# A change to a kernel

A Trainium2 kernel in raw Bass. Each change is traced through the code before it is run; then its result is given, and at the end why.

## The inputs

From the reference program:

~~~python
D_MODEL = 1024
BATCH = 1
SEQ = 512
DEPTH = 2
RET_HEADS = 4
RET_QK_DIM = D_MODEL // RET_HEADS
RET_V_DIM = 2 * RET_QK_DIM
RET_QK_W = RET_HEADS * RET_QK_DIM
RET_V_W = RET_HEADS * RET_V_DIM
RET_CHUNK = 128
ROPE_BASE = 10000.0
SB_HEADS = 16
SB_DIM = 64
SB_W = SB_HEADS * SB_DIM
SB_BLOCK = 128
D_FF = 4 * D_MODEL
N_MOD = 6
EPS = 1e-6
GN_EPS = 1e-5
IN_SPLITS = (RET_QK_W, RET_QK_W, RET_V_W, RET_V_W, SB_W, SB_W, SB_W, D_MODEL, D_MODEL)
IN_W = sum(IN_SPLITS)
kernel_name = "hybrid_retention_stickbreaking_gated_block"
_drawn_inputs = setup_inputs
def setup_inputs(seed: int = 0) -> dict:
    key = jax.random.key(seed)
    ks = jax.random.split(key, 16)
    f32 = jnp.float32
    def w(k, shape, fan_in):
        return jax.random.normal(k, shape, f32) * (fan_in ** -0.5)
    def gain(k, shape):
        return 1.0 + 0.02 * jax.random.normal(k, shape, f32)
    return {
        "x": jax.random.normal(ks[0], (BATCH, SEQ, D_MODEL), f32),
        "c": jax.random.normal(ks[1], (BATCH, D_MODEL), f32),
        "norm_mix_g": gain(ks[2], (DEPTH, D_MODEL)),
        "w_in": w(ks[3], (DEPTH, D_MODEL, IN_W), D_MODEL),
        "w_ret_out": w(ks[4], (DEPTH, RET_V_W, D_MODEL), RET_V_W),
        "w_sb_out": w(ks[5], (DEPTH, SB_W, D_MODEL), SB_W),
        "w_mix_out": w(ks[6], (DEPTH, D_MODEL, D_MODEL), D_MODEL),
        "norm_mlp_g": gain(ks[7], (DEPTH, D_MODEL)),
        "w_up": w(ks[8], (DEPTH, D_MODEL, D_FF), D_MODEL),
        "w_down": w(ks[9], (DEPTH, D_FF, D_MODEL), D_FF),
        "w_ada": w(ks[10], (DEPTH, D_MODEL, N_MOD * D_MODEL), D_MODEL),
        "b_ada": 0.02 * jax.random.normal(ks[11], (DEPTH, N_MOD * D_MODEL), f32),
        "final_g": gain(ks[12], (D_MODEL,)),
    }
def setup_inputs(seed=0):
    import zlib
    import numpy as np
    out = dict(_drawn_inputs(seed))
    spreads = {}
    factors = {'norm_mix_g': 3.283, 'norm_mlp_g': 2.876, 'final_g': 2.878}
    for name, (base, spread) in spreads.items():
        noise = np.random.default_rng([zlib.crc32(name.encode()), seed]).standard_normal(out[name].shape)
        drawn = base * np.exp(spread * noise) if base else spread * noise
        out[name] = __import__('jax').numpy.asarray(drawn.astype(out[name].dtype))
    for name, factor in factors.items():
        out[name] = (out[name] * factor).astype(out[name].dtype)
    return out
~~~

## The kernel

This version passes the check below. Parts that the changes do not touch are left out, as marked.

~~~python
import math
from contextlib import ExitStack
import numpy as np
import concourse.bass as bass
from concourse import mybir
P = 128
D = 1024
SEQ = 512
DEPTH = 2
KT = D // P
TB = SEQ // P
UNIT = 256
# ... lines 13 to 16 left out
D_FF = 4096
QUARTERS = D_FF // D
# ... lines 19 to 30 left out
MIX = SB_OUT + 4
MLP = MIX + 4
# ... lines 33 to 48 left out
OFF = [0, 512, 1024, 896]
WID = [SEQ - P * j for j in range(TB)]
# ... lines 51 to 53 left out
HALVES = (slice(0, HALF), slice(HALF, SEQ))
NORM_STEPS = 2 * KT
# ... lines 56 to 58 left out
RET_UNITS = 6
KH = KT // 2
WHOLE = slice(0, KT)
K_HALVES = (slice(0, KH), slice(KH, KT))
# ... lines 63 to 75 stand in the diff
    layer, at = divmod(2 * pair + unit, LAYER_UNITS)
    return layer * (LAYER_UNITS - SEVENS) + sum(not is_seven(n) for n in range(at))
def low_order(layer):
    order, pair = [], layer * LAYER_PAIRS
    for unit in range(LAYER_UNITS):
# ... lines 81 to 84 left out
class Chain:
    def __init__(self, eng, sem):
        self.eng, self.sem, self.base, self.count = eng, sem, 0, 0
    def mark(self, ins):
        ins.then_inc(self.sem, 1)
# ... lines 90 to 95 left out
def hybrid_trunk(nc, x, c, norm_mix_g, w_in, w_ret_out, w_sb_out, w_mix_out, norm_mlp_g,
# ... lines 97 to 102 left out
    with ctx:
        def sb(name, shape, dt=f32):
            return ctx.enter_context(nc.sbuf_tensor(name, shape, dt))
        def sem(name):
            return ctx.enter_context(nc.semaphore(name))
        x_T = sb("x_T", [P, KT, SEQ])
        h_hi = sb("h_hi", [P, KT, SEQ], f32r)
        h_lo = sb("h_lo", [P, KT, SEQ], f32r)
        y_base = nc.sbuf_base
        y_hi = sb("y_hi", [P, KT, SEQ], f32r)
        y_lo = sb("y_lo", [P, KT, SEQ], f32r)
# ... lines 114 to 132 left out
        wx_hi, wx_lo = (nc.alloc_sbuf_tensor_at(name, [P, 3, PAIRS, P], f32r, offset=ya_base + 4 * 3 * PAIRS * P * i)
# ... lines 134 to 143 left out
        before = sb("before", [P, P + 1])
# ... lines 145 to 205 left out
        def raw_block(s):
            return w_raw[:, s, :, :].rearrange("p k n -> p (k n)").rearrange("p (i q n) -> p q i n", i=PAIRS, q=4)
        A11, A21, A12, A22 = range(4)
        proj = ctx.enter_context(nc.psum_tensor("proj", [P, 2, SEQ], f32))
        att = ctx.enter_context(nc.psum_tensor("att", [P, 6, SEQ], f32))
# ... lines 211 to 214 left out
        def chain_bank(q):
            return att[:, q % 2, 0:HALF]
        FIRST_TILE, FIFTH = att[:, 2, :], att[:, 3, 0:HALF]
# ... lines 218 to 226 stand in the diff
            return att[:, 2 + g % 2, 0:HALF]
        def tail_late(j):
            return att[:, TAIL_BANKS[j], 0:HALF]
        def turned_out(t, half):
            return att[:, (2, 0)[t - 1] + half, :] if t in (1, 2) else proj[:, half, :]
# ... lines 232 to 268 left out
        x_normed, h_half, h_ready = sem("x_normed"), sem("h_half"), sem("h_ready")
# ... lines 270 to 282 left out
        u_ready, u_half, u_split = sem("u_ready"), sem("u_half"), sem("u_split")
# ... lines 284 to 286 left out
        h_summed, t_made, t_half, t_ready = sem("h_summed"), sem("t_made"), sem("t_half"), sem("t_ready")
        b12_copied, tu_made, tu_half, tu_ready = sem("b12_copied"), sem("tu_made"), sem("tu_half"), sem("tu_ready")
        x_added = sem("x_added")
        sums_made, seven_hi, seven_lo, sums_lo = (
            sem("sums_made"), sem("seven_hi"), sem("seven_lo"), sem("sums_lo"))
        made = [None] + [sem(f"made{n}") for n in range(1, 8)]
        first_copied, sixth_copied, fifth_copied = sem("first_copied"), sem("sixth_copied"), sem("fifth_copied")
        u_relued = sem("u_relued")
# ... lines 295 to 299 left out
        block = ctx.enter_context(nc.Block())
# ... lines 301 to 367 left out
        def _(pool):
# ... lines 369 to 388 left out
            def seven_low(layer, unit):
# ... lines 390 to 393 left out
                for k in range(0, KT, 2):
                    ins = pool.tensor_tensor(w_lo[:, 2 * s, k:k + 2, :], w_raw[:, s, k:k + 2, 0:P],
                                             w_hi[:, 2 * s, k:k + 2, :], ALU.subtract)
                ins.then_inc(seven_lo, 1)
                pool.wait_ge(seven_hi, 5 * q + 2)
                for i in range(0, PAIRS, 2):
                    ins = pool.tensor_tensor(wx_lo[:, 0, i:i + 2, :], second[:, i:i + 2, :],
                                             wx_hi[:, 0, i:i + 2, :], ALU.subtract)
                ins.then_inc(seven_lo, 1)
                pool.wait_ge(seven_hi, 5 * q + 3)
                for i in range(0, PAIRS, 2):
                    ins = pool.tensor_tensor(w_lo[:, 2 * s + 1, 2 * i:2 * i + 4:2, :], third[:, i:i + 2, :],
                                             w_hi[:, 2 * s + 1, 2 * i:2 * i + 4:2, :], ALU.subtract)
                ins.then_inc(seven_lo, 1)
                pool.wait_ge(seven_hi, 5 * q + 4)
                pool.wait_ge(sums_made, 4 * q + 4)
                for k in range(1, KT, 4):
                    ins = pool.tensor_tensor(w_lo[:, 2 * s + 1, k:k + 3:2, :], w_raw[:, s, k:k + 3:2, P:2 * P],
                                             w_hi[:, 2 * s + 1, k:k + 3:2, :], ALU.subtract)
                ins.then_inc(lo_ready, 4)
            for layer in range(DEPTH):
                for unit, j, ks in low_order(layer):
# ... lines 416 to 422 left out
                    for k in range(ks.start, ks.stop, 2):
                        ins = pool.tensor_tensor(w_lo[:, slot, k:k + 2, :], w_raw[:, s, k:k + 2, P * j:P * (j + 1)],
                                                 w_hi[:, slot, k:k + 2, :], ALU.subtract)
                    ins.then_inc(lo_ready, (ks.stop - ks.start) // KH)
        @block.scalar
        def _(act):
# ... lines 429 to 443 left out
            for k in range(KT):
                if k % 2:
                    act.wait_ge(x_turned, k + 1)
                    act.activation(x_T[:, k, :], att[:, k % 6, :], ACT.Copy).then_inc(x_ready, 1)
# ... lines 448 to 451 left out
            def split_weights(pair, unit, j, part_of=None):
                s = unit % 2
                if part_of != 1:
                    act.wait_ge(raw_in[s], 16 * (pair + unit // 2 + 1))
                ks = slice(0, KT) if part_of is None else slice(KT // 2 * part_of, KT // 2 * (part_of + 1))
                ins = act.activation(w_hi[:, 2 * s + j, ks, :], w_raw[:, s, ks, P * j:P * (j + 1)], ACT.Copy)
                if part_of != 0:
                    ins.then_inc(hi_ready, 2)
            def split_half(pair, unit, j, kh):
# ... lines 461 to 463 left out
                act.activation(w_hi[:, 2 * s + j, ks, :], w_raw[:, s, ks, P * j:P * (j + 1)],
                               ACT.Copy).then_inc(hi_ready, 1)
            def seven_split(layer, f, j, which):
                s, slot = j % 2, 2 * (j % 2)
                q = seven(layer, f, j)
                if which == 0:
                    act.wait_ge(raw_in[s], 16 * (layer * LAYER_PAIRS + 4 * f + (MLP + j) // 2 + 1))
                    ins = act.activation(w_hi[:, slot, :, :], w_raw[:, s, :, 0:P], ACT.Copy)
                elif which == 1:
                    act.wait_ge(sums_made, 4 * q + 2)
                    ins = act.activation(wx_hi[:, 0, :, :], raw_block(s)[:, A21, :, :], ACT.Copy)
                elif which == 2:
# ... lines 476 to 482 stand in the diff
            def products(pair, unit, j):
                act.wait_ge(proj_done, 2 * plain(pair, unit) + j + 1)
            def added(pair, unit, half):
# ... lines 486 to 491 left out
            def copy_rows(i):
                act.wait_ge(rows_done, i + 1)
                cols = P * FIRST_PIECES[i][2]
                act.activation(row_sum[:, i % 2, 0:cols], att[:, 4 + i % 2, 0:cols], ACT.Copy).then_inc(rows_copied, 1)
# ... lines 496 to 531 left out
            def high_half(n, g):
# ... lines 533 to 535 left out
                act.wait_ge(x_normed, NORM_STEPS * n + g + 1)
# ... lines 537 to 578 left out
            def copy_ada(layer, i, batch):
                act.wait_ge(ada_added, 6 * layer + 3 * i + batch + 1)
                act.activation(ada_rows[:, :], att[:, ADA_BANK, 0:UNIT], ACT.Copy).then_inc(ada_copied, 1)
            def sigmoid(dst, src):
                ins = act.activation(dst, src, ACT.Sigmoid)
                act.preload_act_table_set(EXP_LN)
                return ins
            for layer in range(DEPTH):
# ... lines 587 to 689 left out
                def head_pair_out(n, tile):
                    act.wait_ge(sb_done, n + 1)
                    act.activation(y_hi[:, tile, :], att[:, SB_OUT_BANK:SB_OUT_BANK + 1, :], ACT.Copy).then_inc(sb_half, 1)
# ... lines 693 to 704 left out
                def group(pair, g, at, last):
                    n = 8 * layer + 2 * g
                    logs(n)
                    for half in range(2):
                        act.wait_ge(gate_used, 8 * layer + 2 * g + half + 1)
                        products(pair, at, half)
                        act.activation(gate_t, proj[:, half, :], ACT.Sigmoid).then_inc(bank_free[half], 1)
# ... lines 712 to 730 left out
                    if last:
                        products(pair, at + 2, 0)
                        act.activation(sg[:, 2, :], proj[:, 0, :], ACT.Sigmoid).then_inc(bank_free[0], 1)
                        split_weights(pair, at + 4, 0)
                        products(pair, at + 2, 1)
                        act.activation(sg[:, 3, :], proj[:, 1, :], ACT.Sigmoid).then_inc(bank_free[1], 1)
# ... lines 737 to 757 left out
                for m in range(4):
                    for half in range(2):
                        act.wait_ge(merged_sum, KT * layer + 2 * m + half + 1)
                        act.activation(h_hi[:, 2 * m + half, :], merged_t[:, half, :], ACT.Copy).then_inc(merged_half, 1)
# ... lines 762 to 769 left out
                def split_t(which):
                    act.wait_ge(t_made, 4 * layer + which + 1)
                    act.activation(t_hi[:, which, :, :], t_sum[:, which, :, :], ACT.Copy).then_inc(t_half, 1)
                def split_tu(f, which):
                    n = (QUARTERS - 1) * layer + f
                    act.wait_ge(tu_made, 4 * PAIRS * n + 4 * (PAIRS - 1) + which + 1)
                    act.activation(tu_hi[which], tu_sum[which], ACT.Copy).then_inc(tu_half, 1)
                def high_u(f, k):
                    act.wait_ge(u_ready, KT * (4 * layer + f) + k + 1)
                    if k % 2 == 0 and f < QUARTERS - 1:
                        act.activation(tu_sum[T3][:, k // 2, :], u_bank(0)[:, HALF:SEQ], ACT.Copy).then_inc(b12_copied, 1)
                    act.activation(y_hi[:, k, :], u_bank(k), ACT.Copy).then_inc(u_half, 1)
                def relu_second(q):
                    act.wait_ge(made[4], q + 1)
                    act.wait_ge(joined_22, q + 1)
# ... lines 785 to 791 stand in the diff
                        elif which in (0, 4):
                            split_weights(pair, MLP + j + 1, which // 4)
# ... lines 794 to 800 stand in the diff
                    act.wait_ge(made[1], q + 1)
                    if q > 0:
                        act.wait_ge(joined_11, q)
                    act.activation(relu_t[:, 0, 0:HALF], chain_bank(q), ACT.Copy).then_inc(first_copied, 1)
                    act.wait_ge(made[5], q + 1)
                    if q > 0:
                        act.wait_ge(joined_22, q)
                    act.activation(fifth, FIFTH, ACT.Copy).then_inc(fifth_copied, 1)
                    ahead(1)
                    ahead(2)
                    if after_up:
                        relu_second(q - 1)
                    elif after_seven:
                        act.wait_ge(made[4], q)
                    ahead(4)
                    act.wait_ge(made[6], q + 1)
                    if q > 0:
                        act.wait_ge(joined_12, q)
                    act.activation(relu_t[:, 0, HALF:SEQ], chain_bank(q), ACT.Copy).then_inc(sixth_copied, 1)
                    if after_up:
                        high_u(f, 2 * j - 1)
                    act.wait_ge(made[3], q + 1)
                    ahead(3)
                    if up:
                        act.wait_ge(joined_11, q + 1)
                        act.wait_ge(joined_12, q + 1)
# ... lines 827 to 833 stand in the diff
                            k = 2 * m + half
# ... lines 835 to 862 stand in the diff
                    split_tu(f, T2)
                    seven_split(layer, f, DOWN + 1, 3)
                    split_tu(f, T3)
                    split_tu(f, T4)
                    for d in (1, 2, 3):
                        seven_unit(pair, f, DOWN + d)
                def last_down(pair, f):
                    q = seven(layer, f, DOWN - 1)
                    high_u(f, KT - 2)
                    act.wait_ge(made[7], q + 1)
                    split_weights(pair, MLP + DOWN + 1, 0)
# ... lines 874 to 899 left out
        def _(pe):
# ... lines 901 to 940 left out
            def first_products(ks, js=(0, 1)):
                for j in js:
# ... lines 943 to 945 left out
                    for k in ks:
                        if j == js[0]:
                            pe.wait_ge(h_ready, 2 * (k + 1))
# ... lines 949 to 1154 left out
            for layer in range(DEPTH):
# ... lines 1156 to 1274 left out
                for m in range(6):
                    hi, lo, unit = (y_hi, y_lo, SB_OUT + m) if m < 4 else (h_hi, h_lo, SB_OUT + m)
                    tile_ready = {0: lambda k: pe.wait_ge(sb_ready, 8 * layer + k + 2),
                                  4: lambda k: pe.wait_ge(merged_ready, KT * layer + k + 1)}.get(m)
# ... lines 1279 to 1281 left out
                def half_product(n, w, at, rows, bank, begins, ends):
# ... lines 1283 to 1286 left out
                    last.then_inc(made[n], 1)
# ... lines 1288 to 1298 left out
                def tile_read(f, j, tile):
                    if j < DOWN:
                        pe.wait_ge(u_ready, KT * (4 * layer + f) + 2 * j + tile + 1)
                    else:
                        pe.wait_ge(x_added, 2 * (DOWN_SEVENS * layer + DOWN_RANK[8 * f + j]) + tile + 1)
# ... lines 1304 to 1310 stand in the diff
                    wait_t(f, j, T4)
                    pe.wait_ge(lo_ready, 8 * pair + 4 * (MLP + j) + 4 + LO_CREDIT)
                    pe.wait_ge(joined_22, q + 1)
                    half_product(4, wide, in_slot(2 * s + 1, 1), t_block(j < DOWN, T4), chain_bank(q), False, True)
# ... lines 1315 to 1339 stand in the diff
                    pe.wait_ge(first_copied, q + 1)
                    half_product(6, wx, in_extra(1), t_block(up, T2), chain_bank(q), False, False)
                    pe.wait_ge(fifth_copied, q + 1)
# ... lines 1343 to 1351 stand in the diff
                    pe.wait_ge(sixth_copied, q + 1)
                    pe.wait_ge(seven_lo, 3 * q + 3)
                    half_product(7, wide, in_slot(2 * s + 1, 0), t_block(up, T3), chain_bank(q), False, False)
                def quarter(pair, f):
# ... lines 1356 to 1365 stand in the diff
                            continue
                        for half in range(2):
# ... lines 1368 to 1374 stand in the diff
                if layer < DEPTH - 1:
                    tail_units(2 * layer + 2, first + 4 * (QUARTERS - 1), MLP + 6, y_hi, y_lo, at_layer)
                else:
                    final_unit(first + 4 * (QUARTERS - 1), MLP + 7, y_hi, y_lo, at_layer)
            n = 2 * DEPTH
            for k in range(KT):
                if k == KT // 2:
                    final_mean_square(1, at_layer)
                for t in (2, 3):
                    if t == 3 and k % 4 == 0:
                        pe.wait_ge(*((y_stored_dve, 1) if k == 0 else (y_stored, 1)))
                    if k >= 6:
                        pe.wait_ge(x_normed, NORM_STEPS * n + k + 3)
# ... lines 1388 to 1391 left out
        def _(dve):
# ... lines 1393 to 1424 left out
            def weigh_rows(acc, raw, done):
                own.link(dve.tensor_scalar(acc, raw[:, 0, :], c_act[:, 0:1], None, ALU.mult))
                for k in range(1, KT):
                    ins = dve.scalar_tensor_tensor(acc, raw[:, k, :], c_act[:, k:k + 1], acc, ALU.mult, ALU.add)
                    if k < KT - 1:
                        own.link(ins)
                    else:
                        ins.then_inc(done, 1)
# ... lines 1433 to 1439 left out
            def take_first(i):
# ... lines 1441 to 1443 left out
                if which == 0:
                    ins = dve.tensor_tensor(n_shift[:, cols], att[:, 1, cols], mod[:, cols], ALU.add)
                else:
                    scale = slice(KT + tile, KT + tile + n)
                    own.link(dve.scalar_tensor_tensor(mod[:, scale], att[:, 1, scale], 1.0, mod[:, scale], ALU.add, ALU.add))
                    ins = dve.tensor_tensor(n_scale[:, cols], mod[:, scale], vecs[:, 1, cols], ALU.mult)
                ins.then_inc(first_taken, 1)
                dve.wait_ge(first_taken, i + 1)
            def first_scale(k):
                if k == 0:
                    dve.wait_ge(rstd_ready, 2)
                if k >= 2:
                    dve.wait_ge(h_ready, 2 * (k - 1))
                dve.scalar_tensor_tensor(att[:, 2 + k % 2, :], x_T[:, k, :], n_scale[:, k:k + 1], att[:, 0, :],
                                         ALU.mult, ALU.mult).then_inc(x_normed, 2)
            def first_low(k):
                dve.wait_ge(h_half, 2 * (k + 1))
                dve.scalar_tensor_tensor(h_lo[:, k, :], att[:, 2 + k % 2, :], n_shift[:, k:k + 1], h_hi[:, k, :],
                                         ALU.add, ALU.subtract).then_inc(h_ready, 2)
            def first_rooted(k):
                dve.tensor_tensor(x_rooted[:, k - 4, :], x_T[:, k, :], att[:, 0, :], ALU.mult).then_inc(x_normed, 2)
            def first_whole(k):
                if k >= 6:
                    dve.wait_ge(h_ready, 2 * (k - 1))
# ... lines 1468 to 1502 left out
            def take_ada(layer, i, batch):
# ... lines 1504 to 1508 left out
                ins = dve.tensor_tensor(cols, cols, turned, ALU.add)
                ins.then_inc(ada_taken, 1)
                dve.wait_ge(ada_taken, 6 * layer + 3 * i + batch + 1)
            def products(pair, unit, half):
                dve.wait_ge(proj_done, 2 * plain(pair, unit) + half + 1)
# ... lines 1514 to 1547 left out
            def add_part(n, k, t, pair, unit, gate_col):
# ... lines 1549 to 1554 left out
                ins = dve.scalar_tensor_tensor(x, proj[:, j, HALVES[0]] if m == 0 else tail_late(j), gate, x,
# ... lines 1556 to 1621 left out
            for layer in range(DEPTH):
                first = layer * LAYER_PAIRS
                dve.sem_inc(ada_summed, ADA_CREDIT)
                for i in range(RET_LOOPS):
                    pair = first + RET_PAIRS * i
                    for h in range(2):
# ... lines 1628 to 1664 left out
                        for n, j in enumerate((0, 1, 3, 2)):
                            dve.wait_ge(probs_half, 4 * head + n + 1)
                            ins = dve.tensor_tensor(p_lo[:, OFF[j]:OFF[j] + WID[j]], p_ret[:, OFF[j]:OFF[j] + WID[j]],
# ... lines 1668 to 1727 left out
                def log_weights(n, a):
# ... lines 1729 to 1733 left out
                    dve.tensor_tensor(logits[:, a, :], scores_of(a), logits[:, a, :],
                                      ALU.subtract).then_inc(logits_ready, 1)
# ... lines 1736 to 1738 left out
                def low_output(n, tile):
                    dve.wait_ge(sb_half, n + 1)
                    dve.tensor_tensor(y_lo[:, tile, :], att[:, SB_OUT_BANK:SB_OUT_BANK + 1, :], y_hi[:, tile, :],
                                      ALU.subtract).then_inc(sb_ready, 1)
# ... lines 1743 to 1792 left out
                for m in range(6):
                    for half in range(2):
                        k = 2 * (m % 4) + half
                        if m < 4:
# ... lines 1797 to 1802 left out
                            dve.tensor_tensor(h_lo[:, k, :], merged_t[:, half, :], h_hi[:, k, :],
                                              ALU.subtract).then_inc(merged_ready, 1)
# ... lines 1805 to 1808 left out
                def sum_h(i):
                    dve.tensor_tensor(h_sum[:, 2 * i:2 * i + 2, :], h_hi[:, 2 * i:2 * i + 2, :], h_lo[:, 2 * i:2 * i + 2, :],
                                      ALU.add).then_inc(h_summed, 1)
                def sum_t(which):
                    b11, b12, b21, b22 = (h_sum[:, odd:KT:2, HALVES[tokens]] for odd in range(2) for tokens in range(2))
                    t = [t_sum[:, n, :, :] for n in range(4)]
                    if which == T1:
                        dve.wait_ge(h_summed, PAIRS * (layer + 1))
                    elif which in (T2, T4):
                        dve.wait_ge(t_made, 4 * layer + which)
                    b, a = ((b12, b11), (b22, t[T1]), (b22, b12), (b21, t[T2]))[which]
                    dve.tensor_tensor(t[which], b, a, ALU.subtract).then_inc(t_made, 1)
                def low_t(which):
                    dve.wait_ge(t_half, 4 * layer + which + 1)
                    dve.tensor_tensor(t_lo[:, which, :, :], t_sum[:, which, :, :], t_hi[:, which, :, :],
                                      ALU.subtract).then_inc(t_ready, 1)
                def sum_weights_13(f, j):
                    q, s, block = seven(layer, f, j), j % 2, raw_block(j % 2)
                    dve.wait_ge(raw_in[s], 16 * (first + 4 * f + (MLP + j) // 2 + 1))
                    if q > 0:
                        dve.wait_ge(seven_lo, 3 * q)
                    dve.tensor_tensor(third, block[:, A11, :, :], block[:, A21, :, :], ALU.subtract).then_inc(sums_made, 1)
                    dve.tensor_tensor(block[:, A21, :, :], block[:, A21, :, :], block[:, A22, :, :],
                                      ALU.add).then_inc(sums_made, 1)
# ... lines 1833 to 1846 stand in the diff
                    dve.tensor_tensor(y_lo[:, k, :], u_bank(k), y_hi[:, k, :], ALU.subtract).then_inc(u_split, 1)
                def sum_tu(f, i, which, u):
                    n = 4 * PAIRS * ((QUARTERS - 1) * layer + f) + 4 * i
                    t = [t[:, i, :] for t in tu_sum]
                    early, late = HALVES
                    if which == T1:
                        a, b = t[T3], u[:, early]
                    elif which == T2:
                        dve.wait_ge(tu_made, n + 1)
                        a, b = u[:, late], t[T1]
                    elif which == T3:
                        a, b = u[:, late], t[T3]
                    else:
                        dve.wait_ge(tu_made, n + 2)
                        a, b = u[:, early], t[T2]
                    dve.tensor_tensor(t[which], a, b, ALU.subtract).then_inc(tu_made, 1)
                def low_tu(f, which):
                    n = (QUARTERS - 1) * layer + f
                    dve.wait_ge(tu_half, 4 * n + which + 1)
                    if which == T2:
# ... lines 1867 to 1877 stand in the diff
                    dve.wait_ge(fifth_copied, q + 1)
                    dve.tensor_tensor(att[:, q % 2, HALF:SEQ], fifth, chain_bank(q), ALU.add).then_inc(joined_22, 1)
                def first_of_u(f, m):
                    low_u(f, 2 * m)
                    if f < QUARTERS - 1:
                        dve.wait_ge(b12_copied, PAIRS * ((QUARTERS - 1) * layer + f) + m + 1)
                        sum_tu(f, m, T1, u_bank(0))
                def second_of_u(f, m):
                    low_u(f, 2 * m + 1)
                    if f < QUARTERS - 1:
                        for which in (T2, T3, T4):
                            sum_tu(f, m, which, u_bank(1))
                def add_tile(f, j, tile):
                    q, k = seven(layer, f, j), 2 * (j - DOWN) + tile
                    bank = att[:, q % 2, :] if tile else FIRST_TILE
                    if tile:
                        dve.wait_ge(made[4], q + 1)
# ... lines 1895 to 1897 left out
                        dve.wait_ge(joined_12, q + 1)
                    dve.scalar_tensor_tensor(x_T[:, k, :], bank, mod[:, ds(gates + KT * GATE2 + k, 1)],
                                             x_T[:, k, :], ALU.mult, ALU.add).then_inc(x_added, 1)
# ... lines 1901 to 1914 stand in the diff
                        sum_weights_24(nf, nj)
                    if after_up:
                        first_of_u(*before)
                        square_second(*before)
                        second_of_u(*before)
                    elif after_down:
# ... lines 1921 to 1930 stand in the diff
                                      ALU.add).then_inc(joined_11, 1)
                    dve.wait_ge(made[3], q + 1)
                    dve.wait_ge(sixth_copied, q + 1)
                    dve.tensor_tensor(FIRST_TILE[:, HALF:SEQ], relu_t[:, 0, HALF:SEQ], FIFTH,
# ... lines 1935 to 1972 stand in the diff
                    low_tu(f, T3)
                    seven_unit(f, DOWN + 1)
                    for half in range(2):
                        add_to_x(pair, MLP + DOWN, half, half, gates + KT * GATE2)
                    seven_unit(f, DOWN + 2)
                    seven_unit(f, DOWN + 3)
                def last_down(pair, f):
                    square_first(f, 3)
                    join_22(seven(layer, f, 3))
                    first_of_u(f, 3)
# ... lines 1983 to 2005 left out
    half = RET_QK // 2
# ... lines 2007 to 2029 left out
~~~

## The check

Each version is built for the chip and then run in the instruction-level simulator with its race detector on. The run must end, and the outputs must be finite and agree with the reference within bounds. A version can fail by a data race, a semaphore race, a deadlock, NaN or inf, wrong values, a read of memory that it has not written, or a refusal by the build. The simulator fills memory that was never written with NaN and refuses most reads of bytes that still belong to an earlier tile.

## Change 1, to the kernel above

~~~diff
--- before.py
+++ after.py
@@ -63,13 +63,16 @@
 PAIRS = KT // 2
 T1, T2, T3, T4 = range(4)
 DOWN = 4
-SEVEN_UNITS = ([8 * f + m for f in range(1, QUARTERS) for m in range(DOWN)]
+SEVEN_UNITS = ([DOWN - 1] + [8 * f + m for f in range(1, QUARTERS) for m in range(DOWN)]
                + [8 * f + DOWN + d for f in range(QUARTERS - 1) for d in (1, 2, 3)])
 SEVEN_RANK = {unit: rank for rank, unit in enumerate(sorted(SEVEN_UNITS))}
 DOWN_RANK = {unit: rank for rank, unit in enumerate(sorted(u for u in SEVEN_UNITS if u % 8 >= DOWN))}
 SEVENS, DOWN_SEVENS = len(SEVEN_RANK), len(DOWN_RANK)
 def is_seven(unit):
     return unit - MLP in SEVEN_RANK
+UP_RANK = {unit: rank for rank, unit in enumerate(sorted(u for u in SEVEN_UNITS if u % 8 < DOWN))}
+def up_seven(layer, f, m):
+    return len(UP_RANK) * layer + UP_RANK[8 * f + m]
 def seven(layer, f, j):
     return SEVENS * layer + SEVEN_RANK[8 * f + j]
 def plain(pair, unit):
@@ -218,9 +221,9 @@
         def u_bank(k):
             return att[:, 4 + k % 2, :]
         def first_u(k):
-            return att[:, (4, 0, 2, 0)[k // 2] + k % 2, :]
-        def sums_24(j):
-            return (proj[:, :, :] if 1 <= j < DOWN else att[:, 4:6, :]).rearrange("p a (i n) -> p a i n", i=PAIRS)
+            return att[:, (4, 0, 4)[k // 2] + k % 2, :]
+        def sums_24(f, j):
+            return (att[:, 2:4, :] if f == 0 and j < DOWN else proj[:, :, :] if 1 <= j < DOWN else att[:, 4:6, :]).rearrange("p a (i n) -> p a i n", i=PAIRS)
         def rstd_of(t):
             return att[:, t, 0:HALF]
         def scaled(g):
@@ -476,7 +479,7 @@
                     ins = act.activation(w_hi[:, slot + 1, 0:KT:2, :], third, ACT.Copy)
                 elif which == 3:
                     act.wait_ge(sums_made, 4 * q + 4)
-                    ins = act.activation(wx_hi[:, 1:3, :, :], sums_24(j), ACT.Copy)
+                    ins = act.activation(wx_hi[:, 1:3, :, :], sums_24(f, j), ACT.Copy)
                 else:
                     ins = act.activation(w_hi[:, slot + 1, 1:KT:2, :], w_raw[:, s, 1:KT:2, P:2 * P], ACT.Copy)
                 ins.then_inc(seven_hi, 1)
@@ -785,7 +788,8 @@
                     act.activation(relu_t[:, 1, :], att[:, q % 2, :], ACT.Relu).then_inc(u_relued, 1)
                 def seven_unit(pair, f, j):
                     q, up = seven(layer, f, j), j < DOWN
-                    after_up, after_seven = 1 <= j < DOWN, j != DOWN + 1
+                    after_seven = is_seven(MLP + 8 * f + j - 1)
+                    after_up = after_seven and 1 <= j < DOWN
                     def ahead(which):
                         if is_seven(MLP + 8 * f + j + 1):
                             seven_split(layer, f + (j + 1) // 8, (j + 1) % 8, which)
@@ -794,7 +798,7 @@
                     if after_seven:
                         act.wait_ge(made[7], q)
                     else:
-                        products(pair, MLP + DOWN, 1)
+                        products(pair, MLP + j - 1, 1)
                     ahead(0)
                     if after_up:
                         high_u(f, 2 * j - 2)
@@ -827,7 +831,7 @@
                         act.activation(relu_t[:, 0, :], FIRST_TILE, ACT.Relu).then_inc(u_relued, 1)
                 def up(pair, f):
                     for m in range(DOWN):
-                        if f > 0:
+                        if is_seven(MLP + 8 * f + m):
                             seven_unit(pair, f, m)
                             continue
                         for half in range(2):
@@ -835,28 +839,33 @@
                             products(pair, MLP + m, half)
                             act.activation(relu_t[:, half, :], proj[:, half, :], ACT.Relu).then_inc(bank_free[half], 1)
                             act.wait_ge(bank_free[half], plain(pair, MLP + m) + 2)
-                            if k == 6:
-                                act.wait_ge(tu_made, 4 * (PAIRS * (QUARTERS - 1) * layer + 2))
+                            if k == 4:
+                                act.wait_ge(tu_made, 4 * (PAIRS * (QUARTERS - 1) * layer + 1))
                             act.activation(first_u(k), relu_t[:, half, :], ACT.Square).then_inc(u_ready, 1)
                             act.wait_ge(u_ready, KT * 4 * layer + k + 1)
                             if half == 0:
                                 act.activation(tu_sum[T3][:, m, :], first_u(k)[:, HALF:SEQ], ACT.Copy).then_inc(b12_copied, 1)
                             act.activation(y_hi[:, k, :], first_u(k), ACT.Copy).then_inc(u_half, 1)
-                            if m < 3:
-                                split_weights(pair, MLP + m + 2, half)
-                            if m >= 2:
-                                split_t(2 * (m - 2) + half)
+                            if m == 0:
+                                split_weights(pair, MLP + 2, half)
+                            elif k == 3:
+                                seven_split(layer, 0, 3, 0)
+                                split_t(T1)
+                                split_t(T2)
+                                split_t(T3)
+                                split_t(T4)
+                            elif k == 4:
+                                for which in (1, 2, 4):
+                                    seven_split(layer, 0, 3, which)
+                            elif k == 5:
+                                seven_split(layer, 0, 3, 3)
                 def down(pair, f):
                     q = seven(layer, f, DOWN + 1)
-                    if f > 0:
-                        high_u(f, KT - 2)
-                        act.wait_ge(made[7], q)
-                        seven_split(layer, f, DOWN + 1, 0)
-                        relu_second(q - 1)
-                        high_u(f, KT - 1)
-                    else:
-                        seven_split(layer, f, DOWN + 1, 0)
-                        act.wait_ge(t_made, 4 * (layer + 1))
+                    high_u(f, KT - 2)
+                    act.wait_ge(made[7], q)
+                    seven_split(layer, f, DOWN + 1, 0)
+                    relu_second(q - 1)
+                    high_u(f, KT - 1)
                     for which in (1, 2, 4):
                         seven_split(layer, f, DOWN + 1, which)
                     split_tu(f, T1)
@@ -1304,7 +1313,7 @@
                 def wait_t(f, j, which):
                     if j == DOWN + 1:
                         pe.wait_ge(tu_ready, 4 * ((QUARTERS - 1) * layer + f) + which + 1)
-                    elif f == 1 and j == 0:
+                    elif f == 0 and j == DOWN - 1:
                         pe.wait_ge(t_ready, 4 * layer + which + 1)
                 def fourth(pair, f, j):
                     q, s = seven(layer, f, j), j % 2
@@ -1315,25 +1324,26 @@
                 def seven_unit(pair, f, j):
                     q, s, up = seven(layer, f, j), j % 2, j < DOWN
                     pe.wait_ge(seven_lo, 3 * q + 1)
-                    if j == DOWN + 1 and f == 0:
-                        pe.wait_ge(tu_made, 4 * (PAIRS * (QUARTERS - 1) * layer + PAIRS))
-                    if j >= 2 and j != DOWN + 1 and j != DOWN + 2:
+                    if f == 0 and j == DOWN - 1:
+                        pe.wait_ge(tu_made, 4 * (PAIRS * (QUARTERS - 1) * layer + 2))
+                    elif j in (0, 1):
+                        tile_read(f - 1, DOWN + 2 + j, 1)
+                    elif j == DOWN + 1 or j == DOWN + 2:
+                        if f > 0 or j == DOWN + 2:
+                            tile_read(f, j - 3, 1)
+                    else:
                         tile_read(f, j - 2, 1)
-                    elif j == 0:
-                        tile_read(f - 1, DOWN + 2, 1)
-                    elif j == 1:
-                        tile_read(f - 1, DOWN + 3, 1)
-                    elif f > 0:
-                        tile_read(f, j - 3, 1)
                     half_product(1, wide, in_slot(2 * s, 0), block_of(up, 0, 0), chain_bank(q), True, False)
                     wait_t(f, j, T1)
                     pe.wait_ge(seven_lo, 3 * q + 2)
                     if q > 0:
                         pe.wait_ge(joined_12, q)
+                    if f == 0 and j == DOWN - 1:
+                        pe.wait_ge(sums_lo, q + 1)
                     half_product(5, wx, in_extra(0), t_block(up, T1), FIFTH, True, False)
                     if j == 0:
                         fourth(pair - 4, f - 1, DOWN + 3)
-                    elif j != DOWN + 1:
+                    elif is_seven(MLP + 8 * f + j - 1):
                         fourth(pair, f, j - 1)
                     wait_t(f, j, T2)
                     pe.wait_ge(sums_lo, q + 1)
@@ -1343,9 +1353,9 @@
                     half_product(3, wx, in_extra(2), block_of(up, 1, 1), FIFTH, False, True)
                     if j == 0:
                         tile_read(f - 1, DOWN + 3, 0)
-                    elif j != DOWN + 1:
+                    elif is_seven(MLP + 8 * f + j - 1):
                         tile_read(f, j - 1, 0)
-                    elif f > 0:
+                    elif j == DOWN + 1:
                         tile_read(f, DOWN - 1, 0)
                     half_product(2, wide, in_slot(2 * s, 1), block_of(up, 1, 0), FIRST_TILE[:, 0:HALF], True, True)
                     wait_t(f, j, T3)
@@ -1356,10 +1366,10 @@
                     for m in range(DOWN):
                         if m == f == 0:
                             normed_unit(2 * layer + 1, pair, MLP, at_mlp)
-                        elif f == 0:
+                        elif is_seven(MLP + 8 * f + m):
+                            seven_unit(pair, f, m)
+                        else:
                             whole_unit(pair, MLP + m, h_hi, h_lo)
-                        else:
-                            seven_unit(pair, f, m)
                     for m in range(4 if f < QUARTERS - 1 else 2 if layer < DEPTH - 1 else 3):
                         if is_seven(MLP + 8 * f + DOWN + m):
                             seven_unit(pair, f, DOWN + m)
@@ -1368,7 +1378,7 @@
                             begins = m == half == 0
                             half_unit(pair, MLP + DOWN + m, half, y_hi, y_lo,
                                       (lambda k: pe.wait_ge(u_split, KT * (4 * layer + f) + k + 1)) if begins else None,
-                                      (lambda: fourth(pair, f, DOWN - 1)) if begins and f > 0 else None, 2)
+                                      (lambda: fourth(pair, f, DOWN - 1)) if begins else None, 2)
                 for f in range(QUARTERS - 1):
                     quarter(first + 4 * f, f)
                 quarter(first + 4 * (QUARTERS - 1), QUARTERS - 1)
@@ -1833,14 +1843,14 @@
                 def sum_weights_24(f, j):
                     q, block = seven(layer, f, j), raw_block(j % 2)
                     dve.wait_ge(sums_made, 4 * q + 2)
-                    dve.tensor_tensor(sums_24(j)[:, 0, :, :], block[:, A21, :, :], block[:, A11, :, :],
+                    dve.tensor_tensor(sums_24(f, j)[:, 0, :, :], block[:, A21, :, :], block[:, A11, :, :],
                                       ALU.subtract).then_inc(sums_made, 1)
                     dve.wait_ge(sums_made, 4 * q + 3)
-                    dve.tensor_tensor(sums_24(j)[:, 1, :, :], block[:, A12, :, :], sums_24(j)[:, 0, :, :],
+                    dve.tensor_tensor(sums_24(f, j)[:, 1, :, :], block[:, A12, :, :], sums_24(f, j)[:, 0, :, :],
                                       ALU.subtract).then_inc(sums_made, 1)
                 def low_sums(f, j):
                     dve.wait_ge(seven_hi, 5 * seven(layer, f, j) + 5)
-                    dve.tensor_tensor(wx_lo[:, 1:3, :, :], sums_24(j), wx_hi[:, 1:3, :, :],
+                    dve.tensor_tensor(wx_lo[:, 1:3, :, :], sums_24(f, j), wx_hi[:, 1:3, :, :],
                                       ALU.subtract).then_inc(sums_lo, 1)
                 def low_u(f, k):
                     dve.wait_ge(u_half, KT * (4 * layer + f) + k + 1)
@@ -1867,11 +1877,11 @@
                         dve.wait_ge(tu_made, 4 * PAIRS * (n + 1))
                     dve.tensor_tensor(tu_lo[which], tu_sum[which], tu_hi[which], ALU.subtract).then_inc(tu_ready, 1)
                 def square_first(f, m):
-                    dve.wait_ge(u_relued, 2 * (4 * ((QUARTERS - 1) * layer + f - 1) + m) + 1)
+                    dve.wait_ge(u_relued, 2 * up_seven(layer, f, m) + 1)
                     dve.tensor_tensor(u_bank(0), relu_t[:, 0, :], FIRST_TILE, ALU.mult).then_inc(u_ready, 1)
                 def square_second(f, m):
                     q = seven(layer, f, m)
-                    dve.wait_ge(u_relued, 2 * (4 * ((QUARTERS - 1) * layer + f - 1) + m) + 2)
+                    dve.wait_ge(u_relued, 2 * up_seven(layer, f, m) + 2)
                     dve.tensor_tensor(u_bank(1), relu_t[:, 1, :], att[:, q % 2, :], ALU.mult).then_inc(u_ready, 1)
                 def join_22(q):
                     dve.wait_ge(made[7], q + 1)
@@ -1901,14 +1911,15 @@
                 def seven_unit(f, j):
                     q = seven(layer, f, j)
                     nf, nj = f + (j + 1) // 8, (j + 1) % 8
-                    before_seven, after_up = is_seven(MLP + 8 * nf + nj), 1 <= j < DOWN
+                    before_seven, after_seven = is_seven(MLP + 8 * nf + nj), is_seven(MLP + 8 * f + j - 1)
                     before = (f, j - 1) if j > 0 else (f - 1, 7)
-                    after_down = not after_up and j != DOWN + 1
+                    after_up = after_seven and 1 <= j < DOWN
+                    after_down = after_seven and not after_up
                     if after_up:
                         square_first(*before)
                     elif after_down:
                         add_tile(*before, 0)
-                    if j != DOWN + 1:
+                    if after_seven:
                         join_22(q - 1)
                     if before_seven:
                         sum_weights_13(nf, nj)
@@ -1921,10 +1932,6 @@
                         add_tile(*before, 1)
                     if j == DOWN + 1:
                         low_tu(f, T4)
-                    if f == 0 and j >= DOWN + 2:
-                        low_t(j - DOWN - 1)
-                    elif f == 1 and j == 0:
-                        low_t(T4)
                     dve.wait_ge(made[2], q + 1)
                     dve.wait_ge(first_copied, q + 1)
                     dve.tensor_tensor(FIRST_TILE[:, 0:HALF], relu_t[:, 0, 0:HALF], FIRST_TILE[:, 0:HALF],
@@ -1935,38 +1942,52 @@
                                       ALU.add).then_inc(joined_12, 1)
                     if before_seven:
                         low_sums(nf, nj)
+                def first_pairs(*pairs):
+                    for i in pairs:
+                        dve.wait_ge(b12_copied, PAIRS * (QUARTERS - 1) * layer + i + 1)
+                        for which in range(4):
+                            sum_tu(0, i, which, first_u(2 * i + (which > T1)))
+                def first_low_u(k):
+                    dve.wait_ge(u_half, KT * 4 * layer + k + 1)
+                    dve.tensor_tensor(y_lo[:, k, :], first_u(k), y_hi[:, k, :], ALU.subtract).then_inc(u_split, 1)
+                def first_up():
+                    for i in range(PAIRS):
+                        sum_h(i)
+                    first_low_u(0)
+                    sum_t(T1)
+                    first_low_u(1)
+                    sum_t(T2)
+                    sum_t(T3)
+                    first_low_u(2)
+                    sum_t(T4)
+                    first_pairs(0)
+                    sum_weights_13(0, 3)
+                    first_low_u(3)
+                    first_pairs(1)
+                    sum_weights_24(0, 3)
+                    low_t(T1)
+                    low_t(T2)
+                    first_low_u(4)
+                    low_sums(0, 3)
+                    low_t(T3)
+                    first_low_u(5)
+                    first_pairs(2)
+                    low_t(T4)
+                    seven_unit(0, 3)
                 def up(f):
-                    for m in range(DOWN):
-                        if f > 0:
+                    if f == 0:
+                        first_up()
+                    else:
+                        for m in range(DOWN):
                             seven_unit(f, m)
-                            continue
-                        for half in range(2):
-                            k = 2 * m + half
-                            if m == 1:
-                                sum_h(2 * half)
-                                sum_h(2 * half + 1)
-                            elif m == 2:
-                                sum_t(2 * half)
-                                sum_t(2 * half + 1)
-                            elif k == KT - 1:
-                                sum_weights_13(0, DOWN + 1)
-                                low_t(T1)
-                                sum_weights_24(0, DOWN + 1)
-                            dve.wait_ge(u_half, KT * 4 * layer + k + 1)
-                            dve.tensor_tensor(y_lo[:, k, :], first_u(k), y_hi[:, k, :], ALU.subtract).then_inc(u_split, 1)
-                            for i in {5: (0, 1), 6: (2,), 7: (3,)}.get(k, ()):
-                                dve.wait_ge(b12_copied, PAIRS * (QUARTERS - 1) * layer + i + 1)
-                                for which in range(4):
-                                    sum_tu(0, i, which, first_u(2 * i + (which > T1)))
                 def down(pair, f):
-                    if f > 0:
-                        square_first(f, 3)
-                        join_22(seven(layer, f, 3))
-                        sum_weights_13(f, DOWN + 1)
-                        first_of_u(f, 3)
-                        square_second(f, 3)
-                        second_of_u(f, 3)
-                        sum_weights_24(f, DOWN + 1)
+                    square_first(f, 3)
+                    join_22(seven(layer, f, 3))
+                    sum_weights_13(f, DOWN + 1)
+                    first_of_u(f, 3)
+                    square_second(f, 3)
+                    second_of_u(f, 3)
+                    sum_weights_24(f, DOWN + 1)
                     low_tu(f, T1)
                     low_tu(f, T2)
                     low_sums(f, DOWN + 1)
~~~

### Trace

1. Hunks in order.
- Ranks: `SEVEN_UNITS` gains unit 3, so there are 22 per layer; `UP_RANK` and `up_seven` are new.
- PSUM: `first_u` now uses banks 4,5,0,1,4,5; `sums_24(f, j)` puts unit (0,3) in banks 2 and 3.
- ACT: `seven_split` uses the new `sums_24(f, j)`, and `seven_unit` the new `after_seven`. `up` covers k=0..5, with the splits of unit 3 and all `split_t` calls moved. `down` loses its f=0 branch.
- PE: `wait_t`, the `tile_read` choices, a `sums_lo` wait before product 5, and `fourth` for f=0.
- DVE: `u_relued` values; `low_t` calls leave `seven_unit`; `first_up`, `first_pairs` and `first_low_u` are new, with `sum_h` moved to the front; `down` loses its f=0 branch.

2. Ranks. Sorted, they are 3→0, 5→1, 6→2, 7→3, 8→4, up to 27→21. Layer 1 starts at q=22, so `q % 2` for unit (·,0,3) is 0 in both layers. `up_seven(0,0,3)=0`, `(0,1,0)=1`, and layer 1 starts at 13. `square_first(0,3)` waits `u_relued` 1 and `square_second` waits 2, matching two relus per up seven.

3. Banks 4 and 5 are reused at k=4 and k=5. ACT waits `tu_made` 4*(12*layer+1). `first_pairs(0)` supplies that 4, its T1 reading bank 4 and T2..T4 bank 5. `first_low_u(0)` and `(1)` precede it on DVE, and T1 follows T4's `t_made` wait. ACT's own copies end before `u_half`. Those readers are covered.

4. Does unit 3 overwrite live values in banks 0..3? Its chain uses bank 0, and PE waits `tu_made` 4*(12*layer+2), which is `first_pairs(1)`, the last reader of banks 0 and 1. Products 5 and 2 write banks 3 and 2, where the weight sums sit. `pe.wait_ge(sums_lo, q + 1)` now precedes product 5, and `low_sums` waits `seven_hi` 5q+5, so both readers are done. Earlier scaled values in banks 2 and 3 are behind the `u_half` waits.

5. Could ACT and DVE deadlock? ACT at k=3 needs `t_made` 4 for `split_t`. DVE reaches `sum_t(T4)` needing only `u_half` 3, given at k=2. ACT at k=4 needs `tu_made` 4, then `sums_made` 4q+2 and 4q+3's predecessor work; DVE gives these after `u_half` 4, posted at k=3 before the splits. DVE `first_low_u(4)` needs `u_half` 5 from k=4. `low_sums` needs the fifth split at ACT k=5, which needs `sums_made` 4q+4 from the earlier `sum_weights_24`. `first_pairs(2)` needs `b12_copied` 3 from k=4. The chain moves.

6. Split order and slots. ACT posts `seven_hi` in order 0,1,2,4,3, which Pool's 5q+2, 5q+3 and 5q+4 waits fit. Slots 2 and 3 were unit MLP+1's, and `products(pair, MLP + 1, 1)` has passed at k=3. Split 0 reads columns 0:P, while DVE changes A21, even k with columns P:2P, so they are disjoint. Unit MLP+4 is split inside ACT `seven_unit` by `split_weights(pair, MLP + j + 1, which // 4)`, after `products(MLP+2, 1)`. Each unit is split once.

7. The hand-off to down. `high_u(0,6)` gives `b12_copied` 4, which `first_of_u(0,3)` waits for. `tu_made` reaches 12 after three pairs and 16 after the fourth. `u_ready` is 6 from ACT and then 7 and 8 from the squares. Unit 5 (q=1) uses bank 1, idle since step 4; its FIRST_TILE write waits `tile_read(0,3,0)`, `u_ready` 7. Unit 6 (q=2, bank 0) waits `u_ready` 8. `fourth(pair, 0, 3)` waits `joined_22` 1, given by `join_22` after `made[7]`. Closed.

8. `t` operands. `wait_t` for (0,3) waits each `t_ready` 4*layer+which+1, and all four `low_t` come before DVE's `seven_unit(0, 3)`. `low_t(T4)` needs `t_half` 4 from ACT k=3. Unit (1,0) may drop the wait, since PE already saw T4.

9. The moved `sum_h`. It reads `h_hi[:, 2*i:2*i+2]` and `h_lo[...]` and contains no wait. DVE writes `h_lo`: the first-norm form is `first_low`, and the norm before the MLP is in lines left out. Formerly `sum_h(0)` ran at m == 1, after `dve.wait_ge(u_half, KT * 4 * layer + k + 1)` for k=0 and 1. That wait followed ACT's `products(MLP, ...)`, hence PE's completed reads of every `h_lo` tile behind `h_ready`. It therefore ordered DVE's own `h_lo` writes before the read.

10. Now `first_up` begins with `for i in range(PAIRS): sum_h(i)`, and the first wait, `u_half` 1, comes in `first_low_u(0)` behind all four. Is queue order enough? The Trainium skill's Vector engine page says the drain does not make a same-engine read after write safe without a semaphore, the tail of a just-written tile being seen stale; an intervening operation also removes that measured effect. The kernel nevertheless orders even separated pairs: `sum_t(T4)` waits `t_made` for T2's result with T3 in between, and `sum_tu` T4 waits `n + 2`.

11. Could an existing wait cover it? The `h_half` wait of the last low step proves ACT's `h_hi`, but not DVE's own last `h_lo` writes. In the visible pattern, `first_scale` and `first_whole` wait `h_ready` 2*(k-1), which at k=7, in `first_whole`, reaches tiles 0..5 and leaves 6 and 7 open. `sum_h(3)` reads exactly `h_lo[:, 6:8]`. The lines between the last low step and `up(0)` are left out. The old code had no need of a wait there, because `u_half` supplied one.

12. The remaining places. DVE's `joined_*` values, `low_tu` and `u_split` counts to 8 follow the f>0 path. Placement of `third` and `t_lo` is left out and is not guessed.

13. Weighing. Counts, banks and progress close. One suspicion stays open: `sum_h(3)` reading `h_lo` tiles that the same engine has just written, with the former `u_half` wait gone. Unless an unseen line waits on `h_ready`, the detector is expected to report a data race there, first in layer 0.

Verdict before the run: it fails with a data race (chance of passing: 47 in 100).

### Result

The version failed with a data race.

~~~text
RaceCondition: Single-core race (core 0)
READ(h_lo) without proper synchronization with prior op WRITE(h_lo) which is DVE instruction #674, but this READ is only synchronized with DVE instructions through #673.
Prior Instruction I-21559 : DVE TensorScalarPtr wait:S[h_half]>=31 out=[dt.float32r@h_lo_set+3328:[[4096, 128], [1, 256]]] in=[dt.float32@att_set+1024:[[3072, 128], [1, 256]], dt.float32@n_shift_set+14:[[32, 128], [1, 1]], dt.float32r@h_hi_set+3328:[[4096, 128], [1, 256]]] op0=AluOpType.add reverse0=False op1=AluOpType.subtract reverse1=False apply_transpose=False is_tensor_scalar_addr=False is_scalar_tensor_tensor=True is_tensor_tensor_scan=False negate_second_output=False  update:S[h_ready]++1
Current Instruction I-21565 : DVE TensorTensor out=[dt.float32@ya_set+3072:[[4096, 128], [1, 1024]]] in=[dt.float32r@h_hi_set+3072:[[4096, 128], [1, 1024]], dt.float32r@h_lo_set+3072:[[4096, 128], [1, 1024]]] op=AluOpType.add  update:S[h_summed]++1
~~~

## Trying a fix

Steps 9 to 11 and 13 found this. `sum_h(3)`, I-21565, reads `h_lo` from element 3072. I-21559, DVE instruction #674, writes the second half of tile 6 at 3328 and posts `h_ready`, but the read is synchronized only through #673. The repair supplies a completion wait in `first_up`.

~~~diff
--- before.py
+++ after.py
@@ -1952,4 +1952,5 @@
                     dve.tensor_tensor(y_lo[:, k, :], first_u(k), y_hi[:, k, :], ALU.subtract).then_inc(u_split, 1)
                 def first_up():
+                    dve.wait_ge(h_ready, NORM_STEPS * (2 * layer + 2))
                     for i in range(PAIRS):
                         sum_h(i)
~~~

The writer waits for `h_half` 31, which is 16 + 14 + 1, so the MLP norm of layer 0 ends at 32 and that of layer 1 at 64. If `h_ready` keeps the same count, as is likely, the wait covers tiles 6 and 7 and needs nothing posted later. The `sum_h` calls stay early. The remaining risk is a second fault behind the first: the earlier writes of `h_sum`, `t_sum` or `third` may meet left-out readers of shared bytes. A pass is more likely than not. Chance of passing: 70 in 100.

The patched version passed the check.

The pass confirms that the added wait ends the race and that its count is reached in both layers; the count had rested on left-out norm lines, marked "likely". The feared second fault on shared bytes did not show in the simulator. The patch cures the fault: it orders the last `h_lo` writes before `sum_h`. It keeps the early sums and gives up only their start before those writes complete. The patched version was not run on a chip.

## Why change 1 failed

The deciding rule stands behind the message: a DVE read of bytes the DVE wrote needs a wait that covers the write, or an explicit drain, and issue order does not count.

Before the change the `u_half` waits for k = 0 and 1 stood in front of the `sum_h` calls. They protected them through ACT's `products` and the PE, which likely had waited for every `h_lo` tile (the lines of `normed_unit` are left out).

On a chip the harm is unclear and not run. The Vector engine page says the drain does not make such a read safe, yet one intervening DVE operation removed the measured stale read, and `sum_h(0)` to `sum_h(2)` stand between.

The trace in hindsight. The verdict was right. Steps 9 to 11 decided it.

Step 5 is false in "DVE gives these after `u_half` 4": `first_pairs(0)` and `sum_weights_13(0, 3)`, hence `tu_made` 4 and `sums_made` 4q+2, precede `first_low_u(3)`, which holds the wait for `u_half` 4. Its conclusion of progress stands.

Step 11 rested on left-out lines and used `first_scale`, the first norm's form, as the pattern; the result settles that no wait there covered the write. The pass of the patched version shows that the counts, banks and progress of steps 2 to 8 raised no failure in the simulator.

To carry over. When reads are moved earlier, even reads of bytes that the same engine wrote, list the waits they used to stand behind, including indirect ones through other engines, and check that some wait still covers every write of the bytes read.
